# A change to a kernel

A Trainium2 kernel in Tile. Each change is traced through the code before it is run; then its result is given, and at the end why.

## The inputs

From the reference program:

~~~python
D_MODEL = 1024
BATCH = 1
SEQ = 256
DEPTH = 2
EPS = 1e-6
POOL_WINDOWS = (2, 4, 8, 16)
N_POOL_GROUPS = len(POOL_WINDOWS)
POOL_GROUP_DIM = D_MODEL // N_POOL_GROUPS
HEAD_DIM = 64
HEADS_PER_GROUP = D_MODEL // HEAD_DIM
DILATED_PATTERNS = ((128, 1), (512, 4), (2048, 16))
N_ATT_GROUPS = len(DILATED_PATTERNS)
N_HEADS_TOTAL = N_ATT_GROUPS * HEADS_PER_GROUP
Q_WIDTH = N_HEADS_TOTAL * HEAD_DIM
KV_WIDTH = 2 * Q_WIDTH
MERGED_WIDTH = HEADS_PER_GROUP * HEAD_DIM
QBLK = 128
NEG_INF = -1e30
N_BUCKETS = 32
MAX_EXACT = N_BUCKETS // 2
MAX_DISTANCE = 2048
D_FF_DENSE = ((8 * D_MODEL // 3 + 255) // 256) * 256
N_EXPERTS = 8
TOP_K = 2
D_FF_EXPERT = 7 * D_MODEL // 2
MOE_BLOCK = 256
N_A_LAYERS = DEPTH // 2
N_B_LAYERS = DEPTH - N_A_LAYERS
N_DENSE = (DEPTH + 1) // 2
N_MOE = DEPTH // 2
kernel_name = "yoco_pool_dilated_moe_hybrid"
_drawn_inputs = setup_inputs
def setup_inputs(seed: int = 0) -> dict:
    key = jax.random.key(seed)
    ks = jax.random.split(key, 20)
    def nrm(k, shape, fan_in):
        return jax.random.normal(k, shape, jnp.float32) * (fan_in ** -0.5)
    def gain(k, shape):
        return 1.0 + 0.05 * jax.random.normal(k, shape, jnp.float32)
    return {
        "x": jax.random.normal(ks[0], (BATCH, SEQ, D_MODEL), jnp.float32),
        "a_norm": gain(ks[1], (N_A_LAYERS, D_MODEL)),
        "a_proj": nrm(ks[2], (N_A_LAYERS, N_POOL_GROUPS, POOL_GROUP_DIM, POOL_GROUP_DIM), POOL_GROUP_DIM),
        "a_scale": gain(ks[3], (N_A_LAYERS, D_MODEL)),
        "kv_norm": gain(ks[4], (D_MODEL,)),
        "w_kv": nrm(ks[5], (D_MODEL, KV_WIDTH), D_MODEL),
        "b_norm": gain(ks[6], (N_B_LAYERS, D_MODEL)),
        "w_q": nrm(ks[7], (N_B_LAYERS, D_MODEL, Q_WIDTH), D_MODEL),
        "w_o": nrm(ks[8], (N_B_LAYERS, MERGED_WIDTH, D_MODEL), MERGED_WIDTH),
        "rel_bias": 0.5 * jax.random.normal(ks[9], (N_BUCKETS, N_HEADS_TOTAL), jnp.float32),
        "ffn_norm": gain(ks[10], (DEPTH, D_MODEL)),
        "dense_w_gate": nrm(ks[11], (N_DENSE, D_MODEL, D_FF_DENSE), D_MODEL),
        "dense_w_up": nrm(ks[12], (N_DENSE, D_MODEL, D_FF_DENSE), D_MODEL),
        "dense_w_down": nrm(ks[13], (N_DENSE, D_FF_DENSE, D_MODEL), D_FF_DENSE),
        "moe_router": nrm(ks[14], (N_MOE, D_MODEL, N_EXPERTS), D_MODEL),
        "moe_w_gate": nrm(ks[15], (N_MOE, N_EXPERTS, D_MODEL, D_FF_EXPERT), D_MODEL),
        "moe_w_up": nrm(ks[16], (N_MOE, N_EXPERTS, D_MODEL, D_FF_EXPERT), D_MODEL),
        "moe_w_down": nrm(ks[17], (N_MOE, N_EXPERTS, D_FF_EXPERT, D_MODEL), D_FF_EXPERT),
        "final_norm": gain(ks[18], (D_MODEL,)),
    }
def setup_inputs(seed=0):
    import zlib
    import numpy as np
    out = dict(_drawn_inputs(seed))
    spreads = {}
    factors = {'b_norm': 3.869}
    for name, (base, spread) in spreads.items():
        noise = np.random.default_rng([zlib.crc32(name.encode()), seed]).standard_normal(out[name].shape)
        drawn = base * np.exp(spread * noise) if base else spread * noise
        out[name] = __import__('jax').numpy.asarray(drawn.astype(out[name].dtype))
    for name, factor in factors.items():
        out[name] = (out[name] * factor).astype(out[name].dtype)
    return out
~~~

## The kernel

This version passes the check below. Parts that the changes do not touch are left out, as marked.

~~~python
import math
from contextlib import ExitStack
import numpy as np
import concourse.bacc as _bacc
import concourse.bass as bass
import concourse.tile as tile
from concourse import mybir
from concourse._compat import with_exitstack
from concourse.bass_utils import run_bass_kernel_spmd
F32 = mybir.dt.float32
F32R = mybir.dt.float32r
I32 = mybir.dt.int32
U32 = mybir.dt.uint32
AF = mybir.ActivationFunctionType
ALU = mybir.AluOpType
AX = mybir.AxisListType
PSUM = bass.MemoryType.PSUM
DRAM = bass.MemoryType.DRAM
RING = 11
AHEAD = 3
BUSY = (4, 4)
AQ = 2
FIN = 1
AL = 3
TL = 3
SCL = 2
GL = 1
SCAT = 4
BT = 3
WARM = (11, 0)
LOWS = (9,)
SPLITS = (3, 5, 7)
TURN = 4
P = 128
T = 256
D = 1024
NK = D // P
FF = 2816
NE = 8
FE = 3584
NB = FE // 512
LAG = 2
PHASE_FILL = 224
EPS = 1e-6
NEG = -1e30
WINDOWS = (2, 4, 8, 16)
PATTERNS = ((128, 1), (512, 4), (2048, 16))
NBUCKETS = 32
MAX_EXACT = 16
MAX_DISTANCE = 2048
A_NORM, A_SCALE, KV_NORM, B_NORM, FFN0, FFN1 = 0, 8, 16, 24, 32, 40
SEGS = 5
BIG = 6 * 512 + 4 * SEGS * P
PHASES = 7
EDGE = P + max(WINDOWS)
BAND = EDGE + P
def shape_constants():
    misc = np.zeros((P, 3 * P), np.float32)
    misc[:, 0:P] = np.eye(P)
    misc[:, P:2 * P] = np.triu(np.ones((P, P)), 1)
    misc[:, 2 * P:] = np.arange(1, P + 1)[None, :]
    t = np.arange(T)
    band = np.zeros((len(WINDOWS), T, T), np.float32)
    for g, w in enumerate(WINDOWS):
        inside = (t[:, None] <= t[None, :]) & (t[:, None] > t[None, :] - w)
        cnt = np.minimum(t + 1, w).astype(np.float32)
        band[g] = inside.astype(np.float32) / cnt[None, :] - np.eye(T, dtype=np.float32)
    bands = np.concatenate([band[:, :P, :EDGE], band[:, P:, P:]], axis=2)
    bands = np.ascontiguousarray(bands.transpose(1, 0, 2))
    delta = (4 * (np.arange(P)[None, :] - 63) + np.arange(PHASES)[:, None] - 3).reshape(-1)
    n = np.maximum(delta, 0)
    nf = np.maximum(n, 1).astype(np.float32)
    large = MAX_EXACT + (np.log(nf / np.float32(MAX_EXACT)) / np.float32(math.log(MAX_DISTANCE / MAX_EXACT))
                         * np.float32(NBUCKETS - MAX_EXACT)).astype(np.int32)
    bucket = np.where(n < MAX_EXACT, n, np.minimum(large, NBUCKETS - 1))
    onehot = (np.arange(NBUCKETS)[:, None] == bucket[None, :]).astype(np.float32)
    mask = np.zeros((48, PHASES * P), np.float32)
    for g, (w, d) in enumerate(PATTERNS):
        ok = (delta >= 0) & (delta % d == 0) & (n // d <= w // d)
        mask[16 * g:16 * g + 16] = np.where(ok, 0.0, NEG)[None, :]
    return misc, bands, onehot, mask
@with_exitstack
def trunk(ctx, tc, x, a_norm, a_proj, a_scale, kv_norm, w_kv, b_norm, w_q, w_o, rel_bias,
          ffn_norm, w_gate, w_up, w_down, moe_router, moe_gate, moe_up, moe_down, final_norm,
          c_misc, c_band, c_onehot, c_mask, out):
    nc = tc.nc
    x, out = x[0], out[0]
    a_proj, w_q, w_o = a_proj[0], w_q[0], w_o[0]
    w_gate, w_up, w_down = w_gate[0], w_up[0], w_down[0]
    moe_router, moe_gate, moe_up, moe_down = moe_router[0], moe_gate[0], moe_up[0], moe_down[0]
    cst = ctx.enter_context(tc.tile_pool(name="cst", bufs=1))
    small = ctx.enter_context(tc.tile_pool(name="small", bufs=2))
    rawp = ctx.enter_context(tc.tile_pool(name="rawp", bufs=RING))
    whp = ctx.enter_context(tc.tile_pool(name="whp", bufs=4))
    wlp = ctx.enter_context(tc.tile_pool(name="wlp", bufs=4))
    resid = ctx.enter_context(tc.tile_pool(name="resid", bufs=1))
    psA = ctx.enter_context(tc.tile_pool(name="psA", bufs=2, space=PSUM))
    psC = ctx.enter_context(tc.tile_pool(name="psC", bufs=2, space=PSUM))
    psB = ctx.enter_context(tc.tile_pool(name="psB", bufs=4, space=PSUM))
    dpool = ctx.enter_context(tc.tile_pool(name="dpool", bufs=1, space=DRAM))
    def phase(name, bufs=1, side=None):
        c = ExitStack()
        return c, c.enter_context(tc.tile_pool(name=name, bufs=bufs, side=side, reuse_waits="tile"))
    banks = [psA, psC]
    def bankA(name):
        banks.append(banks.pop(0))
        return banks[-1].tile([P, 512], F32, tag="a", name=name)
    def bankB(name):
        return psB.tile([P, 512], F32, tag="b", name=name)
    pending = []
    clock = [0]
    serial = [0]
    def later(n, fn, rank=1):
        serial[0] += 1
        pending.append((clock[0] + n, rank, serial[0], fn))
    def tick():
        clock[0] += 1
        while True:
            due = [p for p in pending if p[0] <= clock[0]]
            if not due:
                break
            due.sort(key=lambda p: p[:3])
            pending.remove(due[0])
            due[0][3]()
    def flush():
        while pending:
            tick()
    def slot(pool, tag):
        return lambda name: pool.tile([P, 2048], F32, tag=tag, name=name)
    slots = [(slot(rawp, "raw"), True)] * RING
    def load(src, rows, cols, name):
        fn, again = slots.pop(0)
        if again:
            slots.append((fn, again))
        raw = fn(f"raw_{name}")
        v = raw[:, :rows * cols].rearrange("p (k n) -> p k n", k=rows)
        nc.sync.dma_start(v, src.rearrange("(k p) n -> p k n", p=P))
        return v
    part_pools = [(whp, wlp)]
    low_queue = [lambda: None]
    turn = [0]
    def split(raw, name):
        rows, cols = raw.shape[1], raw.shape[2]
        hp_, lp_ = part_pools[turn[0] % len(part_pools)]
        turn[0] += 1
        h = hp_.tile([P, 1024], F32R, tag="wh", name=f"wh_{name}")[:, :rows * cols]
        l = lp_.tile([P, 1024], F32R, tag="wl", name=f"wl_{name}")[:, :rows * cols]
        hv = h.rearrange("p (k n) -> p k n", k=rows)
        lv = l.rearrange("p (k n) -> p k n", k=rows)
        nc.scalar.activation(hv, raw, AF.Copy)
        if low_queue:
            low_queue.append(lambda: nc.vector.tensor_sub(lv, raw, hv.bitcast(F32)))
        else:
            nc.vector.tensor_sub(lv, raw, hv.bitcast(F32))
        return hv, lv
    def mm3(o, terms, start, stop, weights_first):
        n = len(terms)
        for k, (wh, wl, xh, xl) in enumerate(terms):
            for m, xx in enumerate((xh, xl)):
                a, b = (wh, xx) if weights_first else (xx, wh)
                nc.tensor.matmul(o, a, b, start=start and k == 0 and m == 0, stop=False)
        for k, (wh, wl, xh, xl) in enumerate(terms):
            a, b = (wl, xh) if weights_first else (xh, wl)
            nc.tensor.matmul(o, a, b, start=False, stop=stop and k == n - 1)
    steps = []
    ahead = [2]
    flow = {"reach": 0, "parts": {}, "now": 0}
    def step(raw_of, cut, name, mm, post=None):
        steps.append((raw_of, cut, name, mm, post))
    def then(fn):
        steps.append((None, None, None, fn, None))
    def unit(src, rows, cols, name):
        kept = []
        def get():
            if not kept:
                kept.append(load(src, rows, cols, name))
            return kept[0]
        return get
    def prefetch(n, *more, again=True):
        fresh = []
        for raw_of in [e[0] for e in steps[flow["reach"]:] if e[0] is not None]:
            if raw_of not in fresh:
                fresh.append(raw_of)
        for raw_of in fresh[:n]:
            raw_of()
        slots[:0] = [(fn, again) for fn in more]
        for raw_of in fresh[n:n + len(more)]:
            raw_of()
    def split_ahead(want):
        m = flow["now"]
        while m < len(steps) and want >= 0:
            raw_of, cut, name = steps[m][:3]
            if raw_of is not None:
                if m >= flow["reach"]:
                    flow["parts"][m] = split(cut(raw_of()), name) if name else (cut(raw_of()),)
                    flow["reach"] = m + 1
                want -= 1
            m += 1
    def run():
        n = 0
        while n < len(steps):
            raw_of, cut, name, mm, post = steps[n]
            flow["now"] = n
            if raw_of is None:
                mm()
            else:
                split_ahead(ahead[0])
                mm(*flow["parts"].pop(n))
# ... lines 209 to 214 left out
        flow.update(reach=0, now=0)
    def project(src, rows, xh, xl, outs, start, stop, name, post=None):
        u = unit(src, rows, 256, name)
        for j in range(2):
            def mm(wh, wl, j=j):
                mm3(outs(j), [(wh[:, k, :], wl[:, k, :], xh()[:, k, :], xl()[:, k, :]) for k in range(rows)],
                    start, stop, True)
            step(u, lambda raw, j=j: raw[:, :, j * P:(j + 1) * P], f"{name}_{j}", mm, post if j == 1 else None)
    misc = cst.tile([P, 3 * P], F32, name="misc")
    ident = misc[:, 0:P]
    tri = misc[:, P:2 * P]
    iota = misc[:, 2 * P:3 * P]
    vt = cst.tile([P, 48], F32, name="vt")
    ones = cst.tile([P, P], F32, name="ones")
    nc.vector.memset(ones, 1.0)
    mhalf = cst.tile([P, 2], F32, name="mhalf")
    nc.vector.memset(mhalf, -0.5)
    rstds = cst.tile([P, 48], F32, name="rstds")
    taken = []
    def rstd_of(ss, name):
        w = ss.shape[1]
        v = small.tile([P, 2], F32, tag="rv", name=f"rv_{name}")
        nc.vector.tensor_scalar(v[:, :w], ss, 1.0 / D, EPS, op0=ALU.mult, op1=ALU.add)
        r = rstds[:, 2 * len(taken):2 * len(taken) + 2]
        taken.append(name)
        nc.gpsimd.tensor_tensor(r[:, :w], v[:, :w], mhalf[:, :w], op=ALU.pow)
        return r
    def sum_squares(sq, name):
        sqs = small.tile([P, T], F32, tag="dg", name=f"sqs_{name}", bufs=1)
        nc.vector.tensor_reduce(sqs, sq.rearrange("p k t -> p t k"), axis=AX.X, op=ALU.add)
        return sqs
    def token_rstd(sqs, name):
        ps = bankB(f"ps_st_{name}")
        for i in range(2):
            nc.tensor.matmul(ps[:, i:i + 1], sqs[:, i * P:(i + 1) * P], ones[:, 0:1], start=True, stop=True)
        r = rstd_of(ps[:, 0:2], name)
        dg = small.tile([P, 2, P], F32, tag="dg", name=f"dg_{name}", bufs=1)
        for i in range(2):
            nc.vector.tensor_scalar(dg[:, i, :], ident, r[:, i:i + 1], None, op0=ALU.mult)
        return r, dg
    def spread_rstd(dg, name):
        pb = bankB(f"ps_rb_{name}")
        nc.tensor.matmul(pb[:, :T], ones, dg.rearrange("p i t -> p (i t)"), start=True, stop=True)
        rb = cst.tile([P, T], F32, tag="rb", name=f"rb_{name}")
        nc.scalar.activation(rb, pb[:, :T], AF.Copy)
        return rb
    def gained_pair(hi, lo, src, k, off):
        gcol = vt[:, off + k:off + k + 1]
        nc.scalar.activation(hi[:, k, :], src, AF.Copy, scale=gcol)
        nc.vector.scalar_tensor_tensor(lo[:, k, :], src, gcol, hi[:, k, :].bitcast(F32),
                                       op0=ALU.mult, op1=ALU.subtract)
    def by_class(ap):
        return ap.rearrange("p (i r m) -> p m i r", i=2, r=2)
    def natural(ap):
        return ap.rearrange("p (m i r) -> p m i r", i=2, r=2)
    h2 = resid.tile([P, 2, D], F32, name="h2")
    resid.tile([P, 16], F32, name="fill")
    sq = h2.rearrange("p i (k t) -> p (i k) t", t=T)
    hT_ctx, hp = phase("hp", side="right")
    hT = hp.tile([P, NK, T], F32, name="hT")
    bt_ctx, bp = phase("bp", side="right")
    oneh = bp.tile([32, PHASES * P], F32, name="oneh")
    relb = bp.tile([32, 48], F32, name="relb")
    mk = bp.tile([48, PHASES * P], F32, name="mk")
    px_ctx, xp = phase("xp")
    xfH = xp.tile([P, NK, T], F32R, tag="xH", name="xfH")
    xfL = xp.tile([P, NK, T], F32R, tag="xL", name="xfL")
    st_ctx, sp = phase("sp")
    xt = sp.tile([P, 2, D], F32, name="xt")
    nc.sync.dma_start(xt[:, 0, :], x[0:P, :])
    nc.sync.dma_start(xt[:, 1, :], x[P:T, :])
    nc.sync.dma_start(misc, c_misc)
    vrow = sp.tile([48, P], F32, name="vrow")
    for off, src in ((A_NORM, a_norm), (A_SCALE, a_scale), (KV_NORM, kv_norm), (B_NORM, b_norm)):
        flat = src if len(src.shape) == 1 else src[0]
        nc.sync.dma_start(vrow[off:off + 8, :], flat.rearrange("(r c) -> r c", c=P))
    nc.sync.dma_start(vrow[FFN0:FFN0 + 16, :], ffn_norm.rearrange("l (r c) -> (l r) c", c=P))
    band = sp.tile([P, 4, BAND], F32, name="band")
    nc.sync.dma_start(band, c_band)
    aproj = sp.tile([P, 4, 2, T], F32, name="aproj")
    nc.sync.dma_start(aproj, a_proj.rearrange("g (c p) n -> p g c n", p=P))
    xs = sp.tile([P, 2, D], F32, name="xs")
    xT = sp.tile([P, NK, T], F32, name="xT")
    pooled = sp.tile([P, NK, T], F32, name="pooled")
    ss = sp.tile([P, 4], F32, name="ss_x")
    def start():
        warm = bankA("ps_warm")
        def keep_warm(n):
            for _ in range(n):
                nc.tensor.matmul(warm[:, :P], ones, ones, start=True, stop=True)
        def turn_x(i, q, evac):
            pt = bankB(f"ps_xT{i}_{q}")
            for c in range(4):
                k = 4 * q + c
                nc.tensor.transpose(pt[:, c * P:(c + 1) * P], xt[:, i, k * P:(k + 1) * P], ident)
            later(1, lambda: evac(xT[:, 4 * q:4 * q + 4, i * P:(i + 1) * P], pt.rearrange("p (c t) -> p c t", c=4)))
        def copy_act(o, i):
            nc.scalar.activation(o, i, AF.Copy)
        def pool_mm(k):
            g = k // 2
            pp = bankA(f"ps_pool{k}")
            c = slice(k * P, (k + 1) * P)
            nc.tensor.matmul(pp[:, :EDGE], xs[:, 0, c], band[:, g, :EDGE], start=True, stop=True)
            nc.tensor.matmul(pp[:, EDGE:EDGE + P], xs[:, 1, c], band[:, g, EDGE:], start=True, stop=True)
            return pp
        def pool_out(k, pp):
            gcol = vt[:, A_NORM + k:A_NORM + k + 1]
            nc.scalar.activation(pooled[:, k, :].rearrange("p (i t) -> p i t", i=2),
                                 pp[:, :2 * EDGE].rearrange("p (i t) -> p i t", i=2)[:, :, :P], AF.Copy, scale=gcol)
            return lambda: nc.vector.scalar_tensor_tensor(pooled[:, k, P:EDGE], pp[:, P:EDGE], gcol,
                                                          pooled[:, k, P:EDGE], op0=ALU.mult, op1=ALU.add)
        def proj_mm(k):
            g, j = k // 2, k % 2
            pp = bankA(f"ps_proj{k}")
            for c in range(2):
                nc.tensor.matmul(pp[:, :T], aproj[:, g, c, j * P:(j + 1) * P], pooled[:, 2 * g + c, :],
                                 start=(c == 0), stop=(c == 1))
            return pp
        def residual(k, pp):
            nc.vector.scalar_tensor_tensor(by_class(hT[:, k, :]), natural(pp[:, :T]),
                                           vt[:, A_SCALE + k:A_SCALE + k + 1], natural(xT[:, k, :]),
                                           op0=ALU.mult, op1=ALU.add)
        def high_chunk(k):
            nc.scalar.activation(xfH[:, k, :], hT[:, k, :], AF.Copy, scale=vt[:, FFN0 + k:FFN0 + k + 1])
        def low_chunk(k):
            nc.vector.scalar_tensor_tensor(xfL[:, k, :], hT[:, k, :], vt[:, FFN0 + k:FFN0 + k + 1],
                                           xfH[:, k, :].bitcast(F32), op0=ALU.mult, op1=ALU.subtract)
# ... lines 342 to 350 left out
        nc.vector.tensor_add(ss[:, 3:4], ss[:, 1:2], ss[:, 2:3])
        rx.append(rstd_of(ss[:, 3:4], "x1"))
        nc.scalar.activation(xs[:, 0, T:], xt[:, 0, T:], AF.Copy, scale=rx[0][:, 0:1])
        for i in range(2):
            for q in range(2):
                turn_x(i, q, nc.vector.tensor_copy if i == 1 else copy_act)
        keep_warm(WARM[1])
        pv = bankB("ps_vt")
        nc.tensor.transpose(pv[:, :48], vrow, ident[:48, :48])
        for c in (slice(0, T), slice(T, D)):
            nc.vector.tensor_scalar(xs[:, 1, c], xt[:, 1, c], rx[1][:, 0:1], None, op0=ALU.mult)
        nc.vector.tensor_copy(vt, pv[:, :48])
# ... lines 363 to 384 left out
    def squares():
        later(BT, lambda: [nc.sync.dma_start(*p) for p in ((oneh, c_onehot), (relb, rel_bias), (mk, c_mask))])
        later(BT + 6, bias_table)
        for k in range(NK):
            nc.scalar.activation(sq[:, k, :], hT[:, k, :], AF.Square)
        later(1, lambda: ff.__setitem__("sq", sum_squares(sq, "f")), 0)
        later(2, lambda: ff.__setitem__("r", token_rstd(ff["sq"], "f")), 0)
        later(3, lambda: ff.__setitem__("rb", spread_rstd(ff["r"][1], "f")), 0)
    then(start)
    fd = dpool.tile([16, SEGS, 3, P], F32, name="fd")
    SEG_BIAS = ((0, -1), (0, 0), (1, 0), (2, 0), (0, 1))
    def bias_table():
        for c0, w in ((0, 512), (512, PHASES * P - 512)):
            pf = bankB(f"ps_f{c0}")
            nc.tensor.matmul(pf[:48, :w], relb, oneh[:, c0:c0 + w], start=True, stop=True)
            nc.vector.tensor_add(mk[:, c0:c0 + w], pf[:48, :w], mk[:, c0:c0 + w])
        later(1, store_bias)
    def store_bias():
        mkv = mk.rearrange("p (f w) -> p f w", f=PHASES)
        for s, (g, a) in enumerate(SEG_BIAS):
            nc.scalar.dma_start(fd[:, s], mkv[16 * g:16 * g + 16, 2 * a + 2:2 * a + 5, :])
        bt_ctx.close()
    ff = {}
    st = {}
    def after_first():
        st_ctx.close()
        ff["ctx"] = ExitStack()
        fp = ff["ctx"].enter_context(tc.tile_pool(name="fp", bufs=1, reuse_waits="tile"))
        ff["t"] = ff["ctx"].enter_context(tc.tile_pool(name="ft", bufs=2, reuse_waits="tile"))
        ff["H"] = fp.tile([P, FF // P, T], F32R, name="hH")
        ff["L"] = fp.tile([P, FF // P, T], F32R, name="hL")
    def ffn_block(b):
        c0 = b * 256
        ps = {}
        def out_of(nm):
            def f(j):
                if nm not in ps:
                    ps[nm] = bankA(f"ps_{nm}{b}")
                return ps[nm][:, j * T:(j + 1) * T]
            return f
        def gate_done():
            if "rb" not in ff:
                later(1, gate_done)
                return
            if b == 0:
                after_first()
            rb2 = ff["rb"].unsqueeze(1).to_broadcast([P, 2, T])
            s = ps["s"] = ff["t"].tile([P, 2, T], F32, tag="s", name=f"s{b}")
            nc.vector.tensor_mul(s, ps["g"].rearrange("p (j t) -> p j t", j=2), rb2)
            nc.scalar.activation(s, s, AF.Silu)
        def up_done():
            rb2 = ff["rb"].unsqueeze(1).to_broadcast([P, 2, T])
            if "s" not in ps:
                later(1, up_done, 2)
                return
            u = ff["t"].tile([P, 2, T], F32, tag="u", name=f"u{b}")
            nc.vector.tensor_mul(u, ps["u"].rearrange("p (j t) -> p j t", j=2), rb2)
            nc.vector.tensor_mul(u, u, ps["s"])
            hh = ff["H"][:, 2 * b:2 * b + 2, :]
            nc.scalar.activation(hh, u, AF.Copy)
            nc.vector.tensor_sub(ff["L"][:, 2 * b:2 * b + 2, :], u, hh.bitcast(F32))
        project(w_gate[:, c0:c0 + 256], NK, lambda: xfH, lambda: xfL, out_of("g"), True, True, f"g{b}", gate_done)
        project(w_up[:, c0:c0 + 256], NK, lambda: xfH, lambda: xfL, out_of("u"), True, True, f"u{b}", up_done)
    for b in range(FF // 256):
        ffn_block(b)
    def start_down():
        ff["akH"] = xp.tile([P, NK, T], F32R, tag="xH", name="akH")
        ff["akL"] = xp.tile([P, NK, T], F32R, tag="xL", name="akL")
    then(start_down)
    def down_block(b):
        pd = {}
        def out(j):
            if j not in pd:
                pd[j] = bankA(f"ps_d{b}_{j}")
            return pd[j][:, :T]
        def done():
            for j in range(2):
                k = 2 * b + j
                nc.vector.tensor_add(hT[:, k, :], pd[j][:, :T], hT[:, k, :])
                gained_pair(ff["akH"], ff["akL"], hT[:, k, :], k, KV_NORM)
            for k in (2 * b, 2 * b + 1):
                nc.scalar.activation(sq[:, k, :], hT[:, k, :], AF.Square)
            if b == D // 256 - 1:
                st["sq"] = sum_squares(sq, "a")
                later(2, lambda: st.__setitem__("pair", token_rstd(st["sq"], "a")))
                later(3, lambda: st.__setitem__("rb", spread_rstd(st["pair"][1], "a")))
                later(6, residual_tokens)
        r0 = 0
        for rows in (8, 8, 6):
            project(w_down[r0 * P:(r0 + rows) * P, b * 256:(b + 1) * 256], rows,
                    lambda r0=r0, rows=rows: ff["H"][:, r0:r0 + rows, :],
                    lambda r0=r0, rows=rows: ff["L"][:, r0:r0 + rows, :],
                    out, r0 == 0, r0 + rows == FF // P, f"d{b}_{r0}", done if r0 + rows == FF // P else None)
            r0 += rows
    for b in range(D // 256):
        down_block(b)
    at_ctx = ExitStack()
    av = {}
    def start_attention():
        ff["ctx"].close()
        aq_ctx, aqp = phase("aqp")
        av["aq_ctx"], av["aqp"] = aq_ctx, aqp
        av["big_ctx"], av["bigp"] = phase("bigp")
        ap = av["ap"] = at_ctx.enter_context(tc.tile_pool(name="ap", bufs=1, reuse_waits="tile"))
        av["at"] = at_ctx.enter_context(tc.tile_pool(name="at", bufs=2, reuse_waits="tile"))
        av["one"] = ap
        av["aqH"] = aqp.tile([P, NK, T], F32R, tag="aqH", name="aqH")
        av["aqL"] = aqp.tile([P, NK, T], F32R, tag="aqL", name="aqL")
        for k in range(NK):
            later(AQ + k // 2, lambda k=k: gained_pair(av["aqH"], av["aqL"], hT[:, k, :], k, B_NORM))
    then(start_attention)
    wr = cst.tile([P, NK, NE], F32, name="wr")
    def router_weights():
        nc.scalar.dma_start(wr, moe_router.rearrange("(k p) e -> p k e", p=P))
        nc.vector.tensor_mul(wr, wr, vt[:, FFN1:FFN1 + NK].unsqueeze(2).to_broadcast([P, NK, NE]))
    NG = len(PATTERNS)
    kvT = {}
    late_ctx = ExitStack()
    def residual_tokens():
        for i in range(2):
            for q in range(2):
                pt = bankB(f"ps_h1{i}_{q}")
                for c in range(4):
                    nc.tensor.transpose(pt[:, c * P:(c + 1) * P], hT[:, 4 * q + c, i * P:(i + 1) * P], ident)
                nc.scalar.activation(h2[:, i, q * 512:(q + 1) * 512], pt, AF.Copy)
        router_weights()
        hT_ctx.close()
        st["late"] = late_ctx.enter_context(tc.tile_pool(name="late", bufs=8, side="right", reuse_waits="tile"))
    def bias_tile(b):
        tb = av["big"][:, 6 * 512:].rearrange("p (h s c) -> p h s c", h=4, s=SEGS)
        tv = tb.rearrange("p h s c -> p (h s) c")
        for r in range(2):
            for rk in range(2):
                src = bass.AP(tensor=fd.tensor, offset=fd.offset + (4 * b * SEGS * 3 + r + rk) * P,
                              ap=[[1, 64], [3 * P, 4 * SEGS], [1, 64]])
                nc.scalar.dma_start(tv[r * 64:(r + 1) * 64, :, rk * 64:(rk + 1) * 64], src)
        return tb
    SEG_KEYS = (((0, 1), (0, 0), (1, 0), (2, 0)), ((0, 0), (2, 1), (1, 1), (0, 1)))
    def pair_logits(b, j, i):
        pls = [bankB(f"ps_l{b}_{2 * j + r}_{i}") for r in range(2)]
        for s, (g, kt) in enumerate(SEG_KEYS[i]):
            for r in range(2):
                rows = slice(64 * r, 64 * r + 64)
                nc.tensor.matmul(pls[r][:, s * P:(s + 1) * P], kvT["q", g][rows, j, i * P:(i + 1) * P],
                                 kvT["k", g][rows, j, kt * P:(kt + 1) * P], start=True, stop=True)
        return pls
    def scores(b, h, i, pl, tb, sm):
        nm = f"{b}_{h}_{i}"
        lg = av["at"].tile([P, 512], F32, tag="lg", name=f"lg{nm}", bufs=4)
        mx = av["at"].tile([P, 2], F32, tag="mx", name=f"mx{nm}", bufs=4)
        sl = slice(0, 4) if i == 0 else slice(4, 0, -1)
        nc.vector.tensor_tensor_reduce(out=lg.rearrange("p (s c) -> p s c", s=4),
                                       in0=pl.rearrange("p (s c) -> p s c", s=4), in1=tb[:, h, sl, ::-1],
                                       op0=ALU.add, op1=ALU.max, scale=1.0, scalar=-3e38, accum_out=mx[:, 0:1])
        nc.vector.tensor_scalar(mx[:, 1:2], mx[:, 0:1], -1.0, None, op0=ALU.mult)
        nc.scalar.activation(lg, lg, AF.Exp, bias=mx[:, 1:2], accum_out=sm[:, i, h:h + 1])
        return lg
    def transpose_probs(b, h, i, lg):
        nm = f"{b}_{h}_{i}"
        pt = bankB(f"ps_pT{nm}")
        for c in range(4):
            nc.tensor.transpose(pt[:, c * P:(c + 1) * P], lg[:, c * P:(c + 1) * P], ident)
        prT = st["late"].tile([P, 512], F32, tag="prT", name=f"prT{nm}")
        nc.scalar.activation(prT, pt, AF.Copy)
        return prT
    def attend(b, h, i, prT, o):
        for s, (g, kt) in enumerate(SEG_KEYS[i]):
            nc.tensor.matmul(o, prT[:, s * P:(s + 1) * P], kvT["v", g][:, kt, h * 64:(h + 1) * 64],
                             start=(s == 0), stop=(s == 3))
    def merged(sm, on, i, pu):
        nc.vector.reciprocal(sm[:, i, :], sm[:, i, :])
        nc.vector.tensor_mul(on[:, i], pu.rearrange("p (h d) -> p h d", h=4),
                             sm[:, i, :].unsqueeze(2).to_broadcast([P, 4, 64]))
    def merge_tiles(b, pool):
        on = pool.tile([P, 2, 4, 64], F32, tag="on", name=f"on{b}")
        oh = pool.tile([P, 2, T], F32R, tag="oh", name=f"oh{b}")
        ol = pool.tile([P, 2, T], F32R, tag="ol", name=f"ol{b}")
        return on, oh, ol
    def turn_merged(b, on, oh, ol, i):
        po = bankB(f"ps_oT{b}_{i}")
        uf = on[:, i].rearrange("p h d -> p (h d)")
        for j in range(2):
            nc.tensor.transpose(po[:, j * P:(j + 1) * P], uf[:, j * P:(j + 1) * P], ident)
        pov = po[:, :T].rearrange("p (j t) -> p j t", j=2)
        hi = oh[:, :, i * P:(i + 1) * P]
        nc.scalar.activation(hi, pov, AF.Copy)
        nc.vector.tensor_sub(ol[:, :, i * P:(i + 1) * P], pov, hi.bitcast(F32))
    def out_proj(b, o):
        u = unit(w_o[b * 256:(b + 1) * 256, :], 2, D, f"o{b}")
        for n in range(2):
            def mm(wh, wl, n=n):
                oh, ol = o["o"]
                for i in range(2):
                    pw = bankA(f"ps_o{b}_{n}_{i}")
                    mm3(pw, [(wh[:, k, :], wl[:, k, :], oh[:, k, i * P:(i + 1) * P], ol[:, k, i * P:(i + 1) * P])
                             for k in range(2)], True, True, False)
                    hs = h2[:, i, n * 512:(n + 1) * 512]
                    nc.vector.tensor_add(hs, hs, pw)
            step(u, lambda raw, n=n: raw[:, :, n * 512:(n + 1) * 512], f"o{b}_{n}", mm)
    def pairs_of(b):
        if b == 3:
            return [(j, i) for i in range(2) for j in range(2)]
        return [(j, i) for j in range(2) for i in range(2)]
    def items_of(b):
        return [(2 * j + r, i) for j, i in pairs_of(b) for r in range(2)]
    def attention_block(b, prev):
        c0 = b * 256
        cur = {"b": b, "probs": {}}
        def begin():
            av["big"] = av["bigp"].tile([P, BIG], F32, tag="big", name=f"big{b}")
            cur["tb"] = bias_tile(b)
            cur["sm"] = av["at"].tile([P, 2, 4], F32, tag="sm", name=f"sm{b}")
            if prev is not None:
                def bank():
                    prev["U"] = bankB(f"ps_U{prev['b']}")
# ... lines 600 to 603 left out
                def merge():
                    on, oh, ol = merge_tiles(prev["b"], av["one"])
                    prev["o"] = (oh, ol)
                    for i in range(2):
                        merged(prev["sm"], on, i, prev["U"][:, i * T:(i + 1) * T])
                        later(2, lambda i=i: turn_merged(prev["b"], on, oh, ol, i))
                later(8, merge)
        then(begin)
        def key_query(g, nm, src, xs_):
            box = {}
            def out(j):
                if not box:
                    box["p"] = bankA(f"ps_{nm}{b}_{g}")
                return box["p"][:, j * T:(j + 1) * T]
            def done():
# ... lines 619 to 625 left out
                if nm == "k":
                    nc.vector.tensor_mul(dst, pkv, rb2)
                else:
                    nc.vector.scalar_tensor_tensor(dst, pkv, 0.125, rb2, op0=ALU.mult, op1=ALU.mult)
                kvT[nm, g] = dst
            project(src[:, g * D + c0:g * D + c0 + 256], NK, lambda: xs_()[0], lambda: xs_()[1], out, True, True,
                    f"{nm}{b}_{g}", done)
        for g in range(NG):
# ... lines 634 to 638 left out
        def start_scores():
            def do_pair(j, i):
                pls = pair_logits(b, j, i)
                for r in range(2):
                    h = 2 * j + r
                    lg = scores(b, h, i, pls[r], cur["tb"], cur["sm"])
                    later(1, lambda h=h, lg=lg: cur["probs"].__setitem__((h, i), transpose_probs(b, h, i, lg)), 0)
            for n, (j, i) in enumerate(pairs_of(b)):
                later(n, lambda j=j, i=i: do_pair(j, i))
        then(start_scores)
        if b == 3:
            def early():
                prefetch(RING - 1, slot(av["aqp"], "aqH"), slot(av["aqp"], "aqL"))
            then(early)
        def values(g):
# ... lines 654 to 656 left out
            def done():
                vv = av["ap"].tile([P, 2, T], F32, tag=f"v{g}", name=f"vv{b}_{g}")
                for i in range(2):
                    nc.scalar.activation(vv[:, i, :], pv[i][:, :T], AF.Copy, scale=st["pair"][0][:, i:i + 1])
                kvT["v", g] = vv
                if b == 3 and g == NG - 2:
                    big = av["big"] = av["bigp"].tile([P, BIG], F32, tag="big", name="big4")
                    nc.sync.dma_start(big[:, 4096:4096 + D], ffn_norm[1:2, :].to_broadcast([P, D]))
                    prefetch(RING, lambda name: big[:, :2048], lambda name: big[:, 2048:4096])
                if b == 3 and g == NG - 1:
                    prefetch(RING, slot(xp, "xH"), slot(xp, "xL"))
            for kh in range(2):
                def mm(wh, wl, kh=kh):
                    for i in range(2):
                        if kh == 0:
                            pv[i] = bankA(f"ps_v{b}_{g}_{i}")
                        ts = slice(i * P, (i + 1) * P)
                        mm3(pv[i][:, :T], [(wh[:, k, :], wl[:, k, :], ff["akH"][:, 4 * kh + k, ts],
                                            ff["akL"][:, 4 * kh + k, ts]) for k in range(4)],
                            kh == 0, kh == 1, False)
                step(u, lambda raw, kh=kh: raw[:, 4 * kh:4 * kh + 4, :], f"v{b}_{g}_{kh}", mm,
                     done if kh == 1 else None)
        for g in range(NG):
            values(g)
# ... lines 681 to 686 left out
    def moe_pool(name, bufs, side, ctx=mo_ctx):
        return ctx.enter_context(tc.tile_pool(name=name, bufs=bufs, side=side, reuse_waits="tile"))
    def last_merge():
        flush()
        split_ahead(3)
        pU = [bankB(f"ps_U3_{i}") for i in range(2)]
        on, oh, ol = mo["o"] = merge_tiles(3, av["one"])
        def att(h, i):
            attend(3, h, i, prev["probs"][h, i], pU[i][:, h * 64:(h + 1) * 64])
# ... lines 696 to 705 left out
        mo["xm"] = mp.tile([P, 2, D], F32, name="xm")
        mo["ss"] = mp.tile([P, 2, 2], F32, name="ss_m")
        for nm in ("sel", "both", "gat", "pos"):
            mo[nm] = mp.tile([P, 2, NE], F32, name=nm)
        mp.tile([P, PHASE_FILL // 4], F32, name="fill")
        spare = av["big"][:, 4096:]
        mo["grow"], mo["sq"] = spare[:, :D], spare[:, D:D + 512]
        mo["h2T"] = {(n, i): av["at"].tile([P, 4, P], F32, tag="lg", name=f"h2T{n}_{i}", bufs=4)
                     for n in range(2) for i in range(2)}
    then(last_merge)
    def w_mm(wh, wl, n, i):
        on, oh, ol = mo["o"]
        pw = bankA(f"ps_o3_{n}_{i}")
        mm3(pw, [(wh[:, k, :], wl[:, k, :], oh[:, k, i * P:(i + 1) * P], ol[:, k, i * P:(i + 1) * P])
                 for k in range(2)], True, True, False)
        hs = h2[:, i, n * 512:(n + 1) * 512]
        nc.vector.tensor_add(hs, hs, pw)
    def turn_half(n, i):
        pt = bankB(f"ps_h2T{n}_{i}")
        for c in range(4):
            nc.tensor.transpose(pt[:, c * P:(c + 1) * P], h2[:, i, n * 512 + c * P:n * 512 + (c + 1) * P], ident)
        nc.scalar.activation(mo["h2T"][n, i],
                             pt.rearrange("p (c t) -> p c t", c=4), AF.Copy)
    def gain_half(n, i):
        sl = slice(n * 512, (n + 1) * 512)
        nc.vector.tensor_mul(mo["xm"][:, i, sl], h2[:, i, sl], mo["grow"][:, sl])
    def square_half(n, i):
        nc.scalar.activation(mo["sq"], h2[:, i, n * 512:(n + 1) * 512], AF.Square,
                             accum_out=mo["ss"][:, n, i:i + 1])
    def first_half(wh, wl):
        mo["w0"] = (wh, wl)
        w_mm(wh, wl, 0, 0)
        turn_merged(3, *mo["o"], 1)
    def second_half(wh, wl):
        w_mm(wh, wl, 1, 0)
        w_mm(*mo["w0"], 0, 1)
        gain_half(0, 0)
        turn_half(0, 0)
        square_half(0, 0)
        w_mm(wh, wl, 1, 1)
        gain_half(1, 0)
    u3 = unit(w_o[3 * 256:4 * 256, :], 2, D, "o3")
    for n, fn in ((0, first_half), (1, second_half)):
        step(u3, lambda raw, n=n: raw[:, :, n * 512:(n + 1) * 512], f"o3_{n}", fn)
    def route():
        mp = mo["mp"]
        sel, both, gat, pos = (mo[k] for k in ("sel", "both", "gat", "pos"))
# ... lines 753 to 756 left out
        def keep_busy(n):
            for _ in range(n):
                nc.tensor.matmul(spare, mo["o"][1][:, 0, 0:P], mo["o"][2].rearrange("p j t -> p (j t)"),
                                 start=True, stop=True)
        def repeated(v):
            return v.unsqueeze(1).to_broadcast([P, P // NE, NE])
        def logits(i):
            pr = bankB(f"ps_route{i}")
            for k in range(NK):
                nc.tensor.matmul(pr[:, :P], h2T[k // 4, i][:, k % 4, :], repeated(wr[:, k, :]),
                                 start=(k == 0), stop=(k == NK - 1))
            return pr
        def rstd_tile(i):
            sst = small.tile([P, 1], F32, tag="ss", name=f"sst_m{i}")
            nc.vector.tensor_add(sst, ss[:, 0, i:i + 1], ss[:, 1, i:i + 1])
            rm[i] = rstd_of(sst, f"m{i}")
        def choose(i, pr):
            lg = small.tile([P, NE], F32, tag="lgt", name=f"lgt{i}")
            nc.vector.tensor_copy(lg, pr[:, :NE])
            top[i] = small.tile([P, NE], F32, tag="top", name=f"top{i}")
            idx = small.tile([P, NE], U32, tag="idx", name=f"idx{i}")
            idf = small.tile([P, NE], F32, tag="idf", name=f"idf{i}")
            nc.vector.max(top[i], lg)
            nc.vector.max_index(idx, top[i], lg)
            nc.vector.tensor_scalar(idf, idx, 1.0, None, op0=ALU.add)
            nc.vector.tensor_scalar(sel[:, i, :], iota[:, :NE], idf[:, 0:1], None, op0=ALU.is_equal)
            nc.vector.scalar_tensor_tensor(both[:, i, :], iota[:, :NE], idf[:, 1:2], sel[:, i, :],
                                           op0=ALU.is_equal, op1=ALU.add)
        def place(i, pc):
            nc.vector.scalar_tensor_tensor(pos[:, i, :], pc[:, :NE], 1.0, both[:, i, :], op0=ALU.add, op1=ALU.mult)
# ... lines 787 to 798 left out
        pc = [bankB(f"ps_rank{i}") for i in range(2)]
        nc.tensor.matmul(pc[0][:, :P], tri, repeated(both[:, 0, :]), start=True, stop=True)
        keep_busy(BUSY[0])
        choose(1, pr1)
        rstd_tile(1)
        mo["rm"] = rm
        nc.tensor.matmul(pc[1][:, :P], ones, repeated(both[:, 0, :]), start=True, stop=False)
        nc.tensor.matmul(pc[1][:, :P], tri, repeated(both[:, 1, :]), start=False, stop=True)
        keep_busy(BUSY[1])
        at_ctx.close()
        mo["m1"] = moe_pool("m1", 1, "right")
        mo["fin"] = mo["grow"]
        later(FIN, lambda: nc.scalar.dma_start(mo["fin"], final_norm.unsqueeze(0).to_broadcast([P, D])))
        banks[:] = [psA]
        got.append(new_slots(0, ""))
        for i in range(2):
            place(i, pc[i])
            onehot(got[0][0], 0, i, pos)
        gvs = []
        for i in range(2):
            gv = small.tile([P, 4], F32, tag="gv", name=f"gv{i}")
            nc.vector.tensor_scalar(gv[:, 0:1], top[i][:, 1:2], top[i][:, 0:1], rm[i][:, 0:1],
                                    op0=ALU.subtract, op1=ALU.mult)
            gvs.append(gv)
        split_ahead(2)
        for q in range(2):
# ... lines 825 to 827 left out
        def plain_first():
            plain = plain_onehots(0, pos, "")
            later(6, lambda: turn_onehots(0, plain, got[0][3], ""))
        later(10, plain_first)
        def gates():
            pn = bankB("ps_count")
            for i in range(2):
                nc.tensor.matmul(pn[:, :NE], ones, both[:, i, :], start=(i == 0), stop=(i == 1))
            cnt = mp.tile([P, NE + 1], F32, name="cnt")
            nc.vector.tensor_copy(cnt[:, :NE], pn[:, :NE])
            nc.vector.tensor_reduce(cnt[:, NE:NE + 1], cnt[:, :NE], axis=AX.X, op=ALU.max)
            mo["cnt"] = mp.tile([P, NE + 1], I32, name="cnt_i")
# ... lines 840 to 853 left out
    def new_slots(e, sfx):
        m1 = mo["m1"]
        oh = m1.tile([P, 2, P], F32, tag="oh", name=f"oh{sfx}{e}")
        xeH = m1.tile([P, NK, P], F32R, tag="xeH", name=f"xeH{sfx}{e}")
        xeL = m1.tile([P, NK, P], F32R, tag="xeL", name=f"xeL{sfx}{e}")
        ohT = m1.tile([P, 2, P], F32R, tag=f"ohT{e % 2}", name=f"ohT{sfx}{e}")
        return oh, xeH, xeL, ohT
    def onehot(oh, e, i, slot):
        nc.vector.tensor_scalar(oh[:, i, :], iota, slot[:, i, e:e + 1], mo["rm"][i][:, 0:1],
                                op0=ALU.is_equal, op1=ALU.mult)
    def gather(slots, q, name):
        oh, xeH, xeL, ohT = slots
        xm = mo["xm"]
        px = bankB(f"ps_x{name}")
        for c in range(4):
            k = 4 * q + c
            for i in range(2):
                nc.tensor.matmul(px[:, c * P:(c + 1) * P], xm[:, i, k * P:(k + 1) * P], oh[:, i, :],
                                 start=(i == 0), stop=(i == 1))
        pxv = px.rearrange("p (c s) -> p c s", c=4)
        nc.scalar.activation(xeH[:, 4 * q:4 * q + 4, :], pxv, AF.Copy)
        nc.vector.tensor_sub(xeL[:, 4 * q:4 * q + 4, :], pxv, xeH[:, 4 * q:4 * q + 4, :].bitcast(F32))
    def plain_onehots(e, slot, sfx):
        plain = small.tile([P, T], F32, tag="dg", name=f"oh1{sfx}{e}", bufs=1).rearrange("p (i s) -> p i s", i=2)
        for i in range(2):
            nc.vector.tensor_scalar(plain[:, i, :], iota, slot[:, i, e:e + 1], None, op0=ALU.is_equal)
        return plain
    def turn_onehots(e, plain, ohT, sfx):
        po = bankB(f"ps_oh{sfx}{e}")
        for i in range(2):
            nc.tensor.transpose(po[:, i * P:(i + 1) * P], plain[:, i, :], ident)
        nc.scalar.activation(ohT.rearrange("p i t -> p (i t)"), po[:, :T], AF.Copy)
    def moe_unit(src, acc, xs_, k0, start, stop, name, post=None):
        u = unit(src, 4, 512, name)
        for kk in range(2):
            def mm(wh, wl, kk=kk):
                xh, xl = xs_()
                c = k0 + 2 * kk
                mm3(acc(), [(wh[:, k, :], wl[:, k, :], xh[:, c + k, :], xl[:, c + k, :]) for k in range(2)],
                    start and kk == 0, stop and kk == 1, False)
            step(u, lambda raw, kk=kk: raw[:, 2 * kk:2 * kk + 2, :], f"{name}_{kk}", mm, post if kk == 1 else None)
    def native_unit(src, acc, x_, stop, name, post=None):
        u = unit(src, 4, 512, name)
        for kk in range(2):
            def mm(w, kk=kk):
                for k in range(2):
                    nc.tensor.matmul(acc(), x_()[:, 2 * kk + k, :], w[:, k, :], start=False,
                                     stop=stop and kk + k == 2)
            step(u, lambda raw, kk=kk: raw[:, 2 * kk:2 * kk + 2, :], None, mm, post if kk == 1 else None)
    def expert(e, got, sfx, next_expert=None):
        hid = {}
        hidden = [None] * NB
        full = (NB - 1,) if next_expert is None else ()
        def turn_hidden(hs, b):
            pt = bankB(f"ps_hT{sfx}{e}_{b}")
            for c in range(4):
                nc.tensor.transpose(pt[:, c * P:(c + 1) * P], hs[:, c * P:(c + 1) * P], ident)
            ptv = pt.rearrange("p (c s) -> p c s", c=4)
            if b in full:
                hidden[b] = mo["m1"].tile([P, NK, P], F32, tag="xeH", name=f"hid{sfx}{e}_{b}")[:, :4, :]
                nc.scalar.activation(hidden[b], ptv, AF.Copy)
                return
            both = mo["m1"].tile([P, 4, 2, P], F32R, tag="hid", name=f"hid{sfx}{e}_{b}", bufs=3)
# ... lines 917 to 919 left out
        def scatter(yH, yL, n, i):
            ohT = got()[3]
            pz = bankB(f"ps_z{sfx}{e}_{n}_{i}")
            nc.tensor.matmul(pz, ohT[:, i, :], yH, start=True, stop=False)
            nc.tensor.matmul(pz, ohT[:, i, :], yL, start=False, stop=True)
            hsl = h2[:, i, n * 512:(n + 1) * 512]
            nc.vector.scalar_tensor_tensor(hsl, pz, mo["gat"][:, i, e:e + 1], hsl, op0=ALU.mult, op1=ALU.add)
            if e == NE - 1 and not sfx:
                square_out(n, i)
                if (n, i) != (1, 1):
                    later(GL, lambda: gain_out(n, i))
        def hidden_block(b):
            nm = f"{sfx}{e}_{b}"
            ps = {}
            def acc(w):
                def f():
                    if w not in ps:
                        ps[w] = bankA(f"ps_m{w}{nm}")
                    return ps[w]
                return f
            def gate_done():
                hs = ps["h"] = mo["m1"].tile([P, 512], F32, tag=f"hs{b % 2}", name=f"hs{nm}")
                nc.scalar.activation(hs, ps["g"], AF.Silu)
            def up_done():
                nc.vector.tensor_mul(ps["h"], ps["h"], ps["u"])
                later(TL if b == NB - 1 and next_expert is None else TURN, lambda: turn_hidden(ps["h"], b))
            for w, src, fn in (("g", moe_gate, gate_done), ("u", moe_up, up_done)):
                for kh in range(2):
                    moe_unit(src[e, kh * 512:(kh + 1) * 512, b * 512:(b + 1) * 512], acc(w),
                             lambda: (got()[1], got()[2]), 4 * kh, kh == 0, kh == 1, f"m{w}{nm}_{kh}",
                             fn if kh == 1 else None)
        def y_done(n):
            y = mo["m1"].tile([P, 4, 2, P], F32R, tag="hid", name=f"y{sfx}{e}_{n}",
                              bufs=3).rearrange("p c s t -> p (c s t)")
            yH, yL = y[:, :512], y[:, 512:]
            nc.scalar.activation(yH, hid[n], AF.Copy)
            nc.vector.tensor_sub(yL, hid[n], yH.bitcast(F32))
            for i in range(2):
                later((SCAT if next_expert else SCL) + i, lambda i=i: scatter(yH, yL, n, i))
        def down_unit(b, n):
            def acc():
                if n not in hid:
                    hid[n] = psC.tile([P, 512], F32, tag="a", name=f"ps_y{sfx}{e}_{n}")
                return hid[n]
            src = moe_down[e, b * 512:(b + 1) * 512, n * 512:(n + 1) * 512]
            name = f"md{sfx}{e}_{n}_{b}"
            post = (lambda: y_done(n)) if b == NB - 1 else None
            if b in full:
                native_unit(src, acc, lambda: hidden[b], b == NB - 1, name, post)
            else:
                moe_unit(src, acc, lambda: hidden[b], 0, b == 0, b == NB - 1, name, post)
        for b in range(NB):
# ... lines 972 to 983 left out
    def square_out(n, i):
        if "sso" not in mo:
            mo["sso"] = mo["mp"].tile([P, 2, 2], F32, name="ss_o")
            mo["part"] = mo["mp"].tile([P, 2], F32, name="part")
        junk = mo["m1"].tile([P, 512], F32, tag="hs0", name=f"sq_o{n}{i}_{clock[0]}")
        nc.scalar.activation(junk, h2[:, i, n * 512:(n + 1) * 512], AF.Square, accum_out=mo["sso"][:, n, i:i + 1])
        if n == 0:
            nc.gpsimd.tensor_scalar(mo["part"][:, i:i + 1], mo["sso"][:, 0, i:i + 1], 1.0 / D, EPS,
                                    op0=ALU.mult, op1=ALU.add)
    def gain_out(n, i):
        if "xo" not in mo:
            mo["xo"] = av["big"][:, :2048].rearrange("p (i d) -> p i d", i=2)
        sl = slice(n * 512, (n + 1) * 512)
        eng = nc.gpsimd if n == 0 else nc.vector
        eng.tensor_mul(mo["xo"][:, i, sl], h2[:, i, sl], mo["fin"][:, sl])
    for e in range(NE):
        def next_expert(e=e):
            got.append(new_slots(e + 1, ""))
            for i in range(2):
                onehot(got[e + 1][0], e + 1, i, mo["pos"])
            for q in range(2):
                later(5 + 3 * q, lambda q=q: gather(got[e + 1], q, f"{e + 1}_{q}"))
            def plain_next():
                plain = plain_onehots(e + 1, mo["pos"], "")
                later(5, lambda: turn_onehots(e + 1, plain, got[e + 1][3], ""))
            later(5, plain_next)
        expert(e, lambda e=e: got[e], "", next_expert if e + 1 < NE else None)
    with tc.manual_schedule():
        run()
    slots[:] = [(slot(rawp, "raw"), True)] * RING
    cnt_i = mo["cnt"]
    def finish():
        xo, sso = mo["xo"], mo["sso"]
        ro = []
        for i in range(2):
            v = small.tile([P, 1], F32, tag="rv", name=f"rv_o{i}")
            nc.vector.scalar_tensor_tensor(v, sso[:, 1, i:i + 1], 1.0 / D, mo["part"][:, i:i + 1],
                                           op0=ALU.mult, op1=ALU.add)
            ro.append(rstds[:, 14 + 2 * i:15 + 2 * i])
            nc.gpsimd.tensor_tensor(ro[i], v, mhalf[:, 0:1], op=ALU.pow)
        gain_out(1, 1)
# ... lines 1025 to 1030 left out
    with tc.If(top_count > P):
        late = mo["mp"].tile([P, 2, NE], F32, name="late")
# ... lines 1033 to 1055 left out
_INS = ["x", "a_norm", "a_proj", "a_scale", "kv_norm", "w_kv", "b_norm", "w_q", "w_o", "rel_bias", "ffn_norm",
        "dense_w_gate", "dense_w_up", "dense_w_down", "moe_router", "moe_w_gate", "moe_w_up", "moe_w_down",
        "final_norm"]
_BACC = dict(dynamic_dma_scratch_size=512)
_CONSTS = ("misc", "band", "onehot", "mask")
def kernel(**inputs):
# ... lines 1062 to 1065 left out
    args = [nc.dram_tensor(n, a.shape, mybir.dt.from_np(a.dtype), kind="ExternalInput").ap()
            for n, a in arrays.items()]
    out = nc.dram_tensor("out_0_dram", (1, T, D), F32, kind="ExternalOutput").ap()
# ... lines 1069 to 1074 left out
~~~

## The check

Each version is built for the chip and then run in the instruction-level simulator with its race detector on. The run must end, and the outputs must be finite and agree with the reference within bounds. A version can fail by a data race, a semaphore race, a deadlock, NaN or inf, wrong values, a read of memory that it has not written, or a refusal by the build. The simulator fills memory that was never written with NaN and refuses most reads of bytes that still belong to an earlier tile. Tile gives a tile its slot at its first write; tiles of one tag take their slots in the order in which the code first writes them, while other ready work may be reordered; a deadlock over slots is found when the kernel is built.

## Change 1, to the kernel above

~~~diff
--- before.py
+++ after.py
@@ -79,6 +79,51 @@
         ok = (delta >= 0) & (delta % d == 0) & (n // d <= w // d)
         mask[16 * g:16 * g + 16] = np.where(ok, 0.0, NEG)[None, :]
     return misc, bands, onehot, mask
+def phase_cases():
+    cases = []
+    for kind in ("w", "x"):
+        for odd in (64, 192):
+            for even in (0, 128):
+                for lead in (1, 2, 3, 4, 6):
+                    cases.append((kind, odd, even, lead, "fp32"))
+        for odd in (64, 192):
+            for brk in ("turn", "sum", "rows", "wide", "fp32"):
+                for lead in (0, 2, 4):
+                    cases.append((kind, odd, 0, lead, brk))
+    return cases
+GROUP = 24
+def bench_phases(tc, nc, psum, ident):
+    with tc.tile_pool(name="bench", bufs=1) as pool:
+        t = pool.tile([P, 7168], F32R, name="bench")
+        nc.vector.memset(t.bitcast(F32), 0.5)
+        def at(off, k, step, n):
+            a = off // 4 + k * step // 4
+            return t[:, a:a + n]
+        for kind, odd, even, n, brk in phase_cases():
+            lead = psum.tile([P, 512], F32, tag="a", name="ps_lead")
+            one, two = at(0, 0, 512, P).bitcast(F32), at(0, 1, 512, P).bitcast(F32)
+            if brk == "turn":
+                for r in range(4):
+                    nc.tensor.transpose(lead[:, r * P:(r + 1) * P], one, ident)
+            elif brk == "sum":
+                for r in range(4):
+                    nc.tensor.matmul(lead[:, :64], one, two[:, :64], start=(r == 0), stop=(r == 3))
+            elif brk == "rows":
+                for r in range(4):
+                    rows = slice(64 * (r % 2), 64 * (r % 2) + 64)
+                    nc.tensor.matmul(lead[:, r * P:(r + 1) * P], one[rows], two[rows], start=True, stop=True)
+            elif brk == "wide":
+                nc.tensor.matmul(lead, one, at(0, 0, 512, 512).bitcast(F32), start=True, stop=True)
+            else:
+                for r in range(2):
+                    nc.tensor.matmul(lead[:, r * P:(r + 1) * P], one, two, start=True, stop=True)
+            o = psum.tile([P, 512], F32, tag="a", name="ps_bench")
+            for r in range(GROUP):
+                d = even if r < n else odd
+                a, b = at(0, r % 8, 512, P), at(4608 + d, r % 7, 1024, T)
+                if kind == "x":
+                    a, b = at(4608 + d, r % 7, 1024, P), at(0, r % 4, 1024, T)
+                nc.tensor.matmul(o[:, :T], a, b, start=(r == 0), stop=(r == GROUP - 1))
 @with_exitstack
 def trunk(ctx, tc, x, a_norm, a_proj, a_scale, kv_norm, w_kv, b_norm, w_q, w_o, rel_bias,
           ffn_norm, w_gate, w_up, w_down, moe_router, moe_gate, moe_up, moe_down, final_norm,
@@ -279,11 +324,12 @@
     px_ctx, xp = phase("xp")
     xfH = xp.tile([P, NK, T], F32R, tag="xH", name="xfH")
     xfL = xp.tile([P, NK, T], F32R, tag="xL", name="xfL")
+    nc.sync.dma_start(misc, c_misc)
+    bench_phases(tc, nc, psA, ident)
     st_ctx, sp = phase("sp")
     xt = sp.tile([P, 2, D], F32, name="xt")
     nc.sync.dma_start(xt[:, 0, :], x[0:P, :])
     nc.sync.dma_start(xt[:, 1, :], x[P:T, :])
-    nc.sync.dma_start(misc, c_misc)
     vrow = sp.tile([48, P], F32, name="vrow")
     for off, src in ((A_NORM, a_norm), (A_SCALE, a_scale), (KV_NORM, kv_norm), (B_NORM, b_norm)):
         flat = src if len(src.shape) == 1 else src[0]
~~~

### Trace

1. The hunks in order.
- Hunk 1 adds `phase_cases` and `GROUP = 24`. It also adds `bench_phases`, with an SBUF pool `bench` holding one tile `t` of `[P, 7168]` F32R, a VectorE memset of it, and per case two PSUM tiles `lead` and `o` of tag "a", filled by matmuls or transposes.
- Hunk 2 moves the `misc` load up and calls `bench_phases(tc, nc, psA, ident)` between pools `xp` and `sp`. It touches `psA` (2 banks) and `ident`.

2. Case count. Per kind there are 2·2·5 = 20 cases with `brk` "fp32", then 2·5·3 = 30 more, 100 in all. Inside a kind with odd = 64: cases 21-23 are "turn", 24-26 "sum", 27-29 "rows", 30-32 "wide", 33-35 "fp32". The first "rows" case is number 27.

3. SBUF space. `t` takes 7168·4 = 28672 bytes per partition and closes before `sp` opens. `sp` holds xt 8192, vrow 512, band 4·272·4 = 4352 (EDGE = 144, BAND = 272), aproj 8192, xs 8192, xT 8192, pooled 8192, and ss 16. That is about 45.8 KB, larger than `bench`, in the same position beside the same open pools. The peak does not grow.

4. Who writes `t` before its reads? `nc.vector.memset(t.bitcast(F32), 0.5)` covers all 7168 columns as a 4-byte write to SBUF from VectorE, which is legal. Tile orders the TensorE reads after it. The value 0.5 is exact under any rounding. The matmul reads `t` as F32R while its writer wrote F32. Elsewhere F32R operands are written by an instruction with F32R output, for example `nc.scalar.activation(hv, raw, AF.Copy)`. Whether the build rejects an unrounded F32 producer for an F32R matmul operand, the Trainium skill does not say. This stays an open risk of refusal and is not a finding.

5. Bounds of `at`, where `a = off // 4 + k * step // 4`.
- `one` is columns 0:128 and `two` is 128:256. "wide" reads 0:512.
- Kind "w": `a` starts at (r % 8)·128, at most 896:1024. `b` starts at (4608 + d)/4 + (r % 7)·256. For r = 0, d = 0 it is 1152:1408. For r = 12, d = 64 it is 1168 + 1280 = 2448:2704. For r = 23, d = 192 it is 1200 + 512 = 1712:1968. The largest is 1200 + 1536 = 2736:2992.
- Kind "x": `a` is at most 2736:2864 and `b` at most 768:1024.
All of these lie below 7168, and all byte offsets are multiples of 4.

6. The moved `misc` load. There is still one DMA, now placed ahead of the first read of `ident` in "turn". `nc.sync.dma_start(misc, c_misc)` writes all 384 columns and Tile gates the transposes on it. Later readers of `tri` and `iota` see the same bytes. The removed line carried no wait of its own.

7. PSUM slots. `psA` has `bufs=2`, tag "a", shape `[P, 512]` F32, the same as in `bankA`. Case 1 puts `lead` in slot 0 and `o` in slot 1. Case 2's `lead` needs slot 0, which is released once case 1's lead matmuls finish. No tile has a reader and no instruction needs two PSUM tiles, so no cycle over slots forms. Case 100 releases both before `ps_warm`. The `banks` rotation is untouched because `psum.tile` is called directly.

8. The `o` group. There are 24 matmuls with K = 128, M = 128 and N = 256, within one bank. `start` is set at r = 0 and `stop` at r = 23. Values reach 24·128·0.25 = 768, which is finite and never read. Later users of `psA` open their groups with `start=True`, as in `pool_mm`, `proj_mm` and `mm3` with `start and k == 0 and m == 0`, so leftover written-bits are cleared.

9. The full-row lead forms.
- "fp32": two single matmuls into columns 0:128 and 128:256, each with its own start and stop, so nothing accumulates.
- "turn": four fp32 transposes into a four-byte bank, with `ident` in F32.
- "sum": one group into columns 0:64.
- "wide": N = 512, exactly one bank.
All use 128 rows. The Trainium skill page "TensorE: Matmul & The Clock Gate" states that matmuls start and end in program order, and these writes all come from the same full-array tile. None of them conflicts.

10. The "rows" form, run by hand for case 27.
- r = 0: rows 0:64, output columns 0:128.
- r = 1: rows 64:128, columns 128:256.
- r = 2: rows 0:64, columns 256:384.
- r = 3: rows 64:128, columns 384:512.
K = 64, so the operands' start partition makes r = 0 row tile 0 and r = 1 row tile 64. The same TensorE page says the row position follows the operand's start partition and that different row tiles run concurrently. M = 128, so each write covers all four quadrants of the single tile `lead`, which is one bank.

11. Does anything separate r = 0 from r = 1? Their columns are disjoint and no instruction lies between them. Tile gives two TensorE instructions queue order only, which is enough except across row tiles. The Trainium skill page "PSUM — Partial Sum Buffer" states that different row tiles must not access one bank at once and that software has to synchronise them. It adds that such writes into one bank and quadrant raise the collision error at four or more fp32 columns. Here each write has 128 columns. The original `pair_logits` avoids this with `pls = [bankB(...) for r in range(2)]`, one bank per row tile. The new loop has no such split, so `lead` takes unordered writes from two row tiles: a PSUM bank conflict. It recurs in 12 cases (2 kinds · 2 odd · 3 leads).

12. Reuse of the `bench` bytes. `xt` and the rest of `sp` may land on `t`. Tile releases `t` after its last matmul, and the DMAs write those tiles under their own names before any read. The body of `start` is partly left out, but its printed reads of `sp` tiles are of tiles written by unchanged lines. The computed result is not altered, and no timing output replaces it.

13. Ranking. A refusal over the F32 memset feeding F32R matmuls (step 4) would come first, but it rests on unknown builder behaviour. The build could also refuse the row-tile pattern itself, which is likewise unknown. The bank conflict of steps 10-11 follows from printed lines. It is present on every schedule, first at case 27, r = 0 against r = 1, before the real work reaches TensorE. The forecast is a failure by PSUM bank conflict, a data race. The added code is a timing bench, but the version still computes the full result.

Verdict before the run: it fails with a data race (chance of passing: 24 in 100).

### Result

The version failed with a data race.

~~~text
PsumBankConflict: PSUM bank conflict (core 0): PE WRITE(ps_lead_854) and the earlier PE WRITE(ps_lead_854) both use PSUM bank 0, partitions 0-31, and nothing orders them: the earlier instruction is PE instruction #689 and engine PE is only synchronized with PE instructions through #664. PSUM collision: two Tensor Engine matmuls from different row tiles (stationary operands at SBUF partitions 0 and 64, tiling mode 64x128) write the same PSUM bank quadrant (partitions 0-127 and 0-127) without ordering. The PE array runs different row tiles of one tiling mode concurrently; on trn2 this is NRT error 1004 (PSUM_COLLISION) at 4 or more fp32 columns per matmul and silently wrong sums at 1-2 columns.
Prior Instruction I-855 :  PE Matmult wait:S[PE_49]>=664 out=[dt.float32@ps_lead_854_set:[[512, 128], [1, 128]]] in=[dt.float32@bench_112_set+128:[[7168, 64], [1, 128]], dt.float32@bench_112_set:[[7168, 64], [1, 128]]] start_tensor_calc=True stop_tensor_calc=True tile_size=(64, 128) tile_position=(0, 0) 
Current Instruction I-856 :  PE Matmult out=[dt.float32@ps_lead_854_set+128:[[512, 128], [1, 128]]] in=[dt.float32@bench_112_set+458880:[[7168, 64], [1, 128]], dt.float32@bench_112_set+458752:[[7168, 64], [1, 128]]] start_tensor_calc=True stop_tensor_calc=True tile_size=(64, 128) tile_position=(64, 0) 
~~~

## Trying a fix

Steps 10 and 11 found this: PE #689 (I-855, stationary rows from partition 0) and I-856 (rows from 64) write bank 0 of `ps_lead_854`, with PE synchronized only through #664. Each row tile needs its own bank; one from idle `psC` leaves the `psA` rotation alone.

~~~diff
--- before.py
+++ after.py
@@ -93,5 +93,5 @@
     return cases
 GROUP = 24
-def bench_phases(tc, nc, psum, ident):
+def bench_phases(tc, nc, psum, psum2, ident):
     with tc.tile_pool(name="bench", bufs=1) as pool:
         t = pool.tile([P, 7168], F32R, name="bench")
@@ -110,7 +110,8 @@
                     nc.tensor.matmul(lead[:, :64], one, two[:, :64], start=(r == 0), stop=(r == 3))
             elif brk == "rows":
+                pair = (lead, psum2.tile([P, 512], F32, tag="a", name="ps_pair"))
                 for r in range(4):
                     rows = slice(64 * (r % 2), 64 * (r % 2) + 64)
-                    nc.tensor.matmul(lead[:, r * P:(r + 1) * P], one[rows], two[rows], start=True, stop=True)
+                    nc.tensor.matmul(pair[r % 2][:, r * P:(r + 1) * P], one[rows], two[rows], start=True, stop=True)
             elif brk == "wide":
                 nc.tensor.matmul(lead, one, at(0, 0, 512, 512).bitcast(F32), start=True, stop=True)
@@ -326,5 +327,5 @@
     xfL = xp.tile([P, NK, T], F32R, tag="xL", name="xfL")
     nc.sync.dma_start(misc, c_misc)
-    bench_phases(tc, nc, psA, ident)
+    bench_phases(tc, nc, psA, psC, ident)
     st_ctx, sp = phase("sp")
     xt = sp.tile([P, 2, D], F32, name="xt")
~~~

Rows 0:64 now write only `lead`, rows 64:128 only `ps_pair`, so the two row tiles never share a bank. No PSUM is added: `psC` already holds two slots of this shape, and the 12 "rows" cases release them before the trunk's tiles. Reuse of a slot waits for its earlier tile. The remaining risk is a fault behind case 27, such as the reuse of the `bench` bytes by `sp`; the printed lines show none, so a pass is likely. Chance of passing: 87 in 100.

The patched version passed the check.

The pass confirms that a bank per row tile removes the conflict in the "rows" cases and that no further fault hid behind case 27 in the simulator; the patched version was not run on a chip. The patch cures the fault. The alternation of row tiles stays, but the "rows" lead now fills half of two banks instead of one whole bank. A second `psA` tile would also separate the row tiles, at the price of changing that pool's slot rotation.

## Why change 1 failed

The deciding rule is in the Trainium skill page "PSUM — Partial Sum Buffer": two row tiles of one tiling mode must not write one bank and quadrant unordered, even at disjoint columns. Before the change, `pair_logits` kept to it through `pls`, one tile per row tile.

That page puts error 1004 at four or more fp32 columns, and these writes have 128, so a chip run would likely end in that error although `lead` is never read (not run).

The trace in hindsight. Steps 10 and 11 decided it and hold: the case, the pair of writes and the rule are those of the message, and step 2's numbering leads to the same instruction.

The result settles both doubts of step 13. The build refused neither the F32 memset feeding F32R matmuls (step 4) nor the row-tile pattern, since the simulator ran. The patched version keeps that memset. Its pass also supports step 3, the conclusion of step 12, and step 7 for the `psA` slots, in the simulator only. Step 12 leaned on the partly left-out `start` and said so. One clause of step 12 is wrong: DMAs write only `xt`, `vrow`, `band` and `aproj` of the `sp` tiles, while `xs`, `xT`, `pooled` and `ss` are written by compute engines. The forecast does not rest on that clause, since reuse of the `bench` bytes waits for the release of `t` whichever engine writes. The trace named no second fault, and the patched version showed none.

To carry over. When added matmuls slice their operands at different start partitions, such as 0:64 and 64:128, check that no two row tiles of one tiling mode write the same PSUM bank and quadrant without a wait that orders them; in Tile, a PSUM tile of its own for each row tile ensures this. Disjoint columns of one bank and PE queue order do not separate them, even when the output is never read.
